# Four-block mixer and feed-forward network over 512 tokens of width 1024

A Trainium2 kernel in Tile, and a series of changes to it. Each change is traced through the code, then its result is given.

`run` loads eight `x` tiles of 128 features by 512 tokens, then calls `layer1` twice and `layer2` twice; each mixes tokens and applies feed-forward parts. `chunk` walks a recorded weight sequence, and `fetch` loads each chunk into a `raw` tile and splits it into `h` and `lo`, two chunks ahead of the matmuls, so that `dense` sums three products per block in PSUM. `Normed` holds the split activations in 16 tiles, a broadcast factor `rb` and a per-token factor `rt`. Norms use matmuls with `ones` for the mean square, `rstd` on VectorE and PE transposes in `bcast_rows`. Slots and semaphores come from the recorded reads and writes of each tile, and `in_order` adds order-only edges around the opening of `run`.

## The inputs

The reference program's inputs, by name, type and shape:

~~~text
x: float32 [1, 512, 1024]
norm_mix_pre: float32 [2, 1024]
norm_mix_post: float32 [2, 1024]
norm_mlp_pre: float32 [2, 1024]
norm_mlp_post: float32 [2, 1024]
w_in: float32 [2, 1024, 3200]
attn_rel_bias: float32 [2, 6, 257]
conv_w: float32 [2, 31, 256]
conv_b: float32 [2, 256]
conv_ln_g: float32 [2, 256]
conv_ln_b: float32 [2, 256]
w_out: float32 [2, 1024, 1024]
w_up: float32 [2, 1024, 4096]
w_down: float32 [2, 4096, 1024]
ffn1_norm_2: float32 [2, 1024]
ffn1_w_gate_2: float32 [2, 1024, 2816]
ffn1_w_up_2: float32 [2, 1024, 2816]
ffn1_w_down_2: float32 [2, 2816, 1024]
mix_norm_2: float32 [2, 1024]
w_in_2: float32 [2, 1024, 2354]
mla_q_norm_2: float32 [2, 256]
mla_w_uq_2: float32 [2, 256, 576]
mla_kv_norm_2: float32 [2, 128]
mla_w_ukv_2: float32 [2, 128, 768]
nsa_gate_bias_2: float32 [2, 18]
nsa_cmp_pos_k_2: float32 [2, 32, 64]
nsa_cmp_w1_k_2: float32 [2, 2048, 128]
nsa_cmp_w2_k_2: float32 [2, 128, 64]
nsa_cmp_pos_v_2: float32 [2, 32, 64]
nsa_cmp_w1_v_2: float32 [2, 2048, 128]
nsa_cmp_w2_v_2: float32 [2, 128, 64]
w_out_2: float32 [2, 1024, 1024]
ffn2_norm_2: float32 [2, 1024]
ffn2_w_gate_2: float32 [2, 1024, 2816]
ffn2_w_up_2: float32 [2, 1024, 2816]
ffn2_w_down_2: float32 [2, 2816, 1024]
final_norm_2: float32 [1024]
~~~

## The kernel

This version passes the check below. Parts that the changes do not touch are left out, as marked.

~~~python
from contextlib import ExitStack, contextmanager
import numpy as np
import concourse.bacc as bacc
import concourse.bass as bass
import concourse.tile as tile
from concourse import mybir
from concourse.bass_utils import run_bass_kernel_spmd
from concourse.masks import make_identity
F32 = mybir.dt.float32
F32R = mybir.dt.float32r
I32 = mybir.dt.int32
AF = mybir.ActivationFunctionType
ALU = mybir.AluOpType
AX = mybir.AxisListType
PSUM = bass.MemoryType.PSUM
T = 512
D = 1024
KD = D // 128
NEG = -1e30
EPS = 1e-6
HALVES = ((0, 256), (256, 512))
FULL = ((0, 512),)
# ... lines 23 to 30 left out
RAW_BUFS = 3
W_BUFS = 4
AHEAD = 2
WARM = 9
SLOTS = 50
MIX1 = dict(b=6, v=8, c=2)
MIX2 = dict(b=6, v=4, w=4, c=2, x=1)
FFN = dict(a=26)
BANKS = dict(d=3, s=2, t=2, o=1)
LAGS = dict(rq=(1, 0, 2, 3), rk=(2, 1, 3, 2), conv=(0, 1, 0, 1), rg=(1, 2, 2, 1), ca=(0, 2, 1, 1), cg=(0, 2, 0, 2),
# ... lines 41 to 49 left out
CONV_STEP = 2
HEAD1 = 4
HEAD2 = 2
HEAD_STEPS = 2
CHAIN = 2
FACTOR_LAG = 4
# ... lines 56 to 96 left out
    def __init__(self):
        self.chunks, self.pos, self.seq = [], {}, []
# ... lines 99 to 107 left out
    def lin(self, name, l, kname, cols):
        self.add(((kname, l, k), len(cols), (name, l, np.arange(128 * k, 128 * k + 128), cols)) for k in range(KD))
class Blank:
    def __getattr__(self, name):
        return self
    def __call__(self, *args, **kwargs):
        return self
    __getitem__ = __enter__ = __call__
    def __exit__(self, *args):
        return False
PAIRS = [(p, h) for p in range(3) for h in range(2)]
JOBS = dict(
# ... lines 120 to 124 left out
def _order(kinds):
    todo = {k: iter(v) for k, v in JOBS.items()}
    return [(k,) + next(todo[k]) for k in kinds.split()]
# ... lines 128 to 135 left out
def _plan():
# ... lines 137 to 139 left out
    def down(key, name, l, part):
        p.add((key + (l, f, o), 128, (name, l, rr(f), rr(o))) for o in range(8) for f in range(*part))
# ... lines 142 to 179 left out
    return p
def _pack_weights(chunks, inputs):
    w = np.zeros((len(chunks), 128, 1024), np.float32)
    for i, (n, parts) in enumerate(chunks):
# ... lines 184 to 194 left out
VEC = {}
def _vec_cols():
    n = 0
    def put(key, cols):
        nonlocal n
        VEC[key] = (n, cols)
        n += cols
# ... lines 202 to 216 left out
NVEC = _vec_cols()
def _pack_vec(inp):
    v = np.zeros((128, NVEC), np.float32)
    def put(key, a):
        o, n = VEC[key]
        v[:, o:o + n] = a
# ... lines 223 to 239 left out
def _bias_master(rel_bias):
    p = np.arange(128)[:, None]
    c = np.arange(512)[None, :]
    idx = np.clip(p + 384 - c, -128, 128) + 128
    m = rel_bias[:, :, idx]
    m[:, :, np.broadcast_to((c >= 448) & (p < 64), idx.shape)] = NEG
    return np.ascontiguousarray(m.astype(np.float32, copy=False))
# ... lines 247 to 267 left out
    def rope(rot):
        h = rot // 2
        fr = (f(500000.0) ** (-np.arange(h, dtype=f) / f(h))).astype(f)
        a = (pos[None, :] * fr[:, None]).astype(f).astype(np.float64)
        return np.concatenate([np.cos(a)] * 2, 0), np.concatenate([-np.sin(a), np.sin(a)], 0)
# ... lines 273 to 288 left out
CONSTS = ("ident", "one1", "m256", "m64", "tri", "neg1", "identr", "smask", "vec", "cmpv")
class Normed:
    def __init__(self, prog):
        self.hi, self.lo = ([prog.R(n) for _ in range(KD)] for n in ("hh", "hl"))
        self.rb, self.rt = prog.S(s="rb"), prog.SM("rt")
class Prog:
    def __init__(self, nc, tc, es, A, out, plan):
        self.nc, self.tc, self.A, self.out, self.plan = nc, tc, A, out, plan
        P = lambda n, b, **k: es.enter_context(tc.tile_pool(name=n, bufs=b, **k))
        self.cst = P("cst", 1)
        self.small = P("small", 24)
        self.rawp = P("raw", RAW_BUFS)
        self.wp = P("wts", W_BUFS)
        self.slots = P("s", SLOTS)
        self.dram = P("dram", 8, space=bass.MemoryType.DRAM)
        self.pools = {}
        self.ps = {t: P("ps_" + t, b, space=PSUM) for t, b in BANKS.items()}
        self.n = 0
        self.turn = 0
        self.pending, self.after = iter(()), iter(())
        self.eng = ENG0
        self.cur, self.loaded, self.live = -1, 0, {}
        self.asked, self.raws = 0, {}
        self.record = not plan.seq
        if not self.record:
            self.consts()
        else:
            self.__dict__.update(dict.fromkeys(CONSTS, nc))
            self.ones = dict.fromkeys((1024, 256, 128), nc)
    def phase(self, name, **bufs):
        es = ExitStack()
        self.pools = {t: es.enter_context(self.tc.tile_pool(name=self.nm(name + t), bufs=b)) for t, b in bufs.items()}
        return es
    def nm(self, s):
        self.n += 1
        return f"{s}_{self.n}"
    def S(self, dt=F32, s="t"):
        return self.slots.tile([128, 512], dt, tag="s", name=self.nm(s))
    def R(self, s="r"):
        return self.S(F32R, s)
    def AR(self, s="a"):
        return self.pools["a"].tile([128, 512], F32R, tag="a", name=self.nm(s))
    def big(self, dt=F32, s="big"):
        return self.pools["b"].tile([128, 1280], dt, tag="b", name=self.nm(s))
    def V(self, s="v"):
        return self.pools["v"].tile([128, 384], F32, tag="v", name=self.nm(s))
    def W(self, s="w"):
        return self.pools["w"].tile([128, 256], F32, tag="w", name=self.nm(s))
    def SM(self, s="sm"):
        return self.small.tile([128, 32], F32, tag="sm", name=self.nm(s))
    def bank(self, t, w):
        return self.ps[t].tile([128, w], F32, tag=t, name=self.nm("p" + t))
    def pd(self, w=512):
        return self.bank("d", w)
    def psc(self, w=512):
        return self.bank("s", w)
    def ptr(self, w=512):
        return self.bank("t", w)
    def po(self, w=512):
        return self.bank("o", w)
    def pf(self, w=512):
        turns = "".join(t * b for t, b in BANKS.items())
        self.turn = (self.turn + 1) % len(turns)
        return self.bank(turns[self.turn], w)
    @contextmanager
    def in_order(self, last, names):
        if self.record:
            yield
            return
        seen = self.nc.cur_bb.bb.instructions
        n, engines = len(seen), [getattr(mybir.EngineType, e) for e in names.split()]
        yield
        for i in list(seen[n:]):
            if i.engine not in engines:
                continue
            if i.engine in last:
                self.tc.add_manual_dep(i, last[i.engine], mybir.DependencyInfo(
                    mybir.DependencyClass.NoSync, mybir.DependencyReason.DATA), reason="in_order")
            last[i.engine] = i.name
    def consts(self):
        nc, A = self.nc, self.A
        def c(nm, shape, dt=F32):
            return self.cst.tile(shape, dt, tag=nm, name=nm)
        self.ident = c("ident", [128, 128])
        make_identity(nc, self.ident)
        self.ones = {}
        for d in (1024, 256, 128):
            self.ones[d] = c(f"ones{d}", [128, 1])
            nc.vector.memset(self.ones[d], 1.0 / d)
        self.one1 = c("one1", [128, 1])
        nc.vector.memset(self.one1, 1.0)
        self.m256 = c("m256", [128, 128])
        nc.vector.memset(self.m256, 1.0 / 256)
        self.m64 = c("m64", [128, 128])
        nc.vector.memset(self.m64, 0.0)
        nc.vector.memset(self.m64[0:64, 0:64], 1.0 / 64)
        nc.vector.memset(self.m64[64:128, 64:128], 1.0 / 64)
        self.tri = c("tri", [128, 128], F32R)
        nc.gpsimd.memset(self.tri.bitcast(F32), -1.0)
        nc.gpsimd.affine_select(self.tri, self.tri, pattern=[[-1, 128]], compare_op=ALU.is_ge,
                                fill=0.0, base=0, channel_multiplier=1)
        self.neg1 = c("neg1", [128, 128], F32R)
        nc.gpsimd.memset(self.neg1.bitcast(F32), -1.0)
        self.identr = c("identr", [128, 128], F32R)
        nc.vector.tensor_copy(self.identr, self.ident)
        self.smask = c("smask", [128, 128], F32R)
        nc.gpsimd.memset(self.smask.bitcast(F32), NEG)
        nc.gpsimd.affine_select(self.smask, self.smask, pattern=[[-1, 128]], compare_op=ALU.is_ge,
                                fill=0.0, base=0, channel_multiplier=1)
        nc.scalar.activation(c("warm", [128, 1]), self.one1, AF.Copy)
        ps = self.po(128)
        for _ in range(WARM):
            nc.tensor.matmul(ps, self.m256, self.m256, start=True, stop=True)
        self.vec = c("vec", [128, NVEC])
        self.cmpv = c("cmpv", [128, 4])
    def late_consts(self):
        if not self.record:
            self.nc.sync.dma_start(self.cmpv, self.A["cmpv"])
    def v(self, key, l, j=0, n=1):
        o, _ = VEC[key, l]
        return self.vec[:, o + j:o + j + n]
    def chunk(self, c):
        nc, seq = self.nc, self.plan.seq
        recent = seq[max(0, self.cur + 1 - W_BUFS):self.cur + 1]
        if c not in recent:
            self.cur += 1
            if self.record:
                seq.append(c)
            assert seq[self.cur] == c
        self.fetch(self.cur + 1 + AHEAD)
        return self.live[c]
    def fetch_raw(self, end):
        seq = self.plan.seq
        while self.asked < min(end, len(seq)):
            i = seq[self.asked]
            self.asked += 1
            n = self.plan.chunks[i][0]
            raw = self.raws[i] = self.rawp.tile([128, 1024], F32, tag="raw", name=self.nm("raw"))
            self.nc.sync.dma_start(raw[:, :n], self.A["w"][i][:, :n])
    def fetch(self, end):
        nc, seq = self.nc, self.plan.seq
        while self.loaded < min(end, len(seq)):
            i = seq[self.loaded]
            self.loaded += 1
            self.fetch_raw(self.loaded)
            raw = self.raws.pop(i)
            n = self.plan.chunks[i][0]
            h = self.wp.tile([128, 1024], F32R, tag="wh", name=self.nm("wh"))
            lo = self.wp.tile([128, 1024], F32R, tag="wl", name=self.nm("wl"))
            nc.scalar.activation(h[:, :n], raw[:, :n], AF.Copy)
            eng = nc.gpsimd if self.eng["wlo"] == "g" else nc.vector
            eng.tensor_tensor(lo[:, :n], raw[:, :n], h[:, :n].bitcast(F32), op=ALU.subtract)
            self.live[i] = (h, lo, raw)
    def blk(self, key):
        c, o, w = self.plan.pos[key]
        h, lo, _ = self.chunk(c)
        return h[:, o:o + w], lo[:, o:o + w]
    def blk_raw(self, key):
        c, o, w = self.plan.pos[key]
        return self.chunk(c)[2][:, o:o + w]
    def dense(self, ps, keys, rh, rl, t0=0, t1=512, first=True, last=True):
        mm, n = self.nc.tensor.matmul, len(keys)
        for j, key in enumerate(keys):
            h, lo = self.blk(key)
            mm(ps, h, rh[j][:, t0:t1], start=first and j == 0, stop=False)
            mm(ps, h, rl[j][:, t0:t1], start=False, stop=False)
            mm(ps, lo, rh[j][:, t0:t1], start=False, stop=last and j == n - 1)
    def lin(self, name, l, hd, bank=None):
        ps = (bank or self.pd)()
        self.dense(ps, [(name, l, k) for k in range(KD)], hd.hi, hd.lo)
        return ps
    def lin_tok(self, name, l, hd, width, tt, banks, sink):
        mm = self.nc.tensor.matmul
        ps = {t: b(width) for t, b in zip(tt, banks)}
        for k in range(KD):
# ... lines 464 to 469 left out
            self.step()
        def end():
            for t in tt:
                sink(t, ps[t], hd.rt[:, t:t + 1])
        return end
    def scaled(self, ps, hd, s="sc"):
        t = self.S(s=s)
        self.nc.vector.tensor_tensor(t, ps, hd.rb, op=ALU.mult)
        return t
    def open_mix(self, tok, names, l, hd, sink, halves):
        name, width = tok
        ps, ends = [self.pd() for _ in names], []
        for t0, t1 in HALVES if halves else FULL:
            ends.append(self.lin_tok(name, l, hd, width, range(t0 // 128, t1 // 128),
                                     (self.psc, self.pd) if halves and t0 == 0 else (self.psc, self.ptr) * 2, sink))
            for p, nm in zip(ps, names):
                self.dense(p[:, t0:t1], [(nm, l, k) for k in range(KD)], hd.hi, hd.lo, t0, t1)
                self.step()
            self.drain()
        for end in ends:
            end()
        return ps
    def copy(self, kind, dst, src, scale=None):
        nc, e = self.nc, self.eng[kind]
        if e == "a":
            nc.scalar.activation(dst, src, AF.Identity, scale=1.0 if scale is None else scale)
        elif scale is None:
            (nc.vector if e == "v" else nc.gpsimd).tensor_copy(dst, src)
        else:
            (nc.vector if e == "v" else nc.gpsimd).tensor_scalar(dst, src, scale, None, op0=ALU.mult)
    def hi(self, dst, src, scale=1.0):
        self.nc.scalar.activation(dst, src, AF.Copy, scale=scale)
    def lo(self, dst, src, hi, scale=None):
        if scale is None:
            self.nc.vector.tensor_tensor(dst, src, hi.bitcast(F32), op=ALU.subtract)
        else:
            self.nc.vector.scalar_tensor_tensor(dst, src, scale, hi.bitcast(F32), op0=ALU.mult, op1=ALU.subtract)
    def split(self, src, scale=None, s="sp"):
        h, l = self.R(s + "h"), self.R(s + "l")
        self.hi(h, src, 1.0 if scale is None else scale)
        self.lo(l, src, h, scale)
        return h, l
    def movings(self, src, scale=None):
# ... lines 513 to 521 left out
        return out
    def qk(self, ps, st, mv, c, stop=True):
        m, lo = mv
        self.nc.tensor.matmul(ps, st, m[:, c], start=True, stop=False)
        self.nc.tensor.matmul(ps, st, lo[:, c], start=False, stop=stop)
    def still(self, src, half, scale=None):
        a, b = slice(64 * half, 64 * half + 64), slice(64 - 64 * half, 128 - 64 * half)
        s = self.R("st")
        self.hi(s[a], src[a], 1.0 if scale is None else scale)
        self.lo(s[b], src[a], s[a], scale)
        return s
    def rstd(self, pc, n):
        nc = self.nc
        v, y, a = (self.SM(x)[:, :n] for x in "vya")
        yi = y.bitcast(I32)
        nc.vector.tensor_scalar(v, pc, EPS, None, op0=ALU.add)
# ... lines 538 to 540 left out
            nc.vector.tensor_tensor(a, y, y, op=ALU.mult)
            nc.vector.scalar_tensor_tensor(a, a, -0.5, v, op0=ALU.mult, op1=ALU.mult)
            nc.vector.scalar_tensor_tensor(y, a, 1.5, y, op0=ALU.add, op1=ALU.mult)
        return y
    def bcast_rows(self, y, nt, g, bank=None):
        nc = self.nc
        bt = self.S(s="bt")
        nc.vector.tensor_copy(
            bt[:, :nt * 128].rearrange("p (n r) -> p n r", n=nt * g),
            y.rearrange("p (n o) -> p n o", o=1).to_broadcast([128, nt * g, 128 // g]))
        rb = (bank or self.ptr)(nt * 128)
        for t in range(nt):
            s = slice(128 * t, 128 * t + 128)
            nc.tensor.transpose(rb[:, s], bt[:, s], self.ident)
        return rb
    def mean_rstd(self, accs, d, t0=0, t1=512, bank=None):
        nc, nt = self.nc, (t1 - t0) // 128
        pc = (bank or self.ptr)(nt)
        for t in range(nt):
            for i, acc in enumerate(accs):
                nc.tensor.matmul(pc[:, t:t + 1], acc[:, t0 + 128 * t:t0 + 128 * t + 128], self.ones[d],
                                 start=i == 0, stop=i == len(accs) - 1)
        return self.rstd(pc, nt)
    def rms_bcast(self, accs, d, t0=0, t1=512, bank=None):
        return self.bcast_rows(self.mean_rstd(accs, d, t0, t1, bank), (t1 - t0) // 128, 1, bank)
    def add_sq(self, acc, x, first):
        nc = self.nc
        if first:
            nc.scalar.activation(acc, x, AF.Square)
            return
        t = self.S(s="sq")
        w = t[:, :acc.shape[-1]]
        nc.scalar.activation(w, x, AF.Square)
        nc.vector.tensor_tensor(acc, acc, w, op=ALU.add)
    def gained(self, x, g, hd, k, t0=0, t1=512):
        s, g = slice(t0, t1), g[:, k:k + 1]
        self.nc.scalar.activation(hd.hi[k][:, s], x[:, s], AF.Identity, scale=g)
        self.nc.vector.scalar_tensor_tensor(hd.lo[k][:, s], x[:, s], g, hd.hi[k][:, s].bitcast(F32),
                                            op0=ALU.mult, op1=ALU.subtract)
    def factor_parts(self, hd, accs, lag=0):
        for _ in range(lag):
            yield
        y = self.mean_rstd(accs, 1024, bank=self.po)
        self.nc.vector.tensor_copy(hd.rt[:, 0:4], y)
        yield
        yield
        self.nc.scalar.activation(hd.rb, self.bcast_rows(y, 4, 1, self.po), AF.Copy)
    def factor(self, hd, accs):
        for _ in self.factor_parts(hd, accs):
            pass
    def softmax(self, scores, master, gate=None, negated=True):
        nc = self.nc
        st = self.SM("st")
        P = self.big(s="P")
        P = [P[:, o:o + 128 * (qt + 1)] for qt, o in enumerate((0, 128, 384, 768))]
# ... lines 596 to 621 left out
    KOFF = (0, 512, 896, 1152)
    def key_parts(self, t):
        return [t[:, o:o + 512 - 128 * kt] for kt, o in enumerate(self.KOFF)]
# ... lines 625 to 636 left out
    def pipeline(self, jobs):
        going = []
        def advance():
            for entry in list(going):
                kind, job, stage, wait = entry
                if wait:
                    entry[3] -= 1
                elif next(job, self) is self:
                    going.remove(entry)
                else:
                    entry[2:] = stage + 1, (LAGS.get(kind, ()) + (0,) * 32)[stage + 1]
        for kind, job in jobs:
            advance()
            next(job)
            going.append([kind, job, 0, (LAGS.get(kind, ()) + (0,))[0]])
        while going:
            advance()
    def pv(self, po, v, o, pts, start=True, stop=True):
        for kt in range(4):
            for i, pt in enumerate(pts):
                a = 64 * i
                self.nc.tensor.matmul(po[a:a + 64, 128 * kt:512], v[kt][:, o + a:o + a + 64], pt[kt],
                                      start=start and kt == 0, stop=stop and kt == 3, skip_group_check=True)
    def mix1(self, l, hd, halves):
        nc, A = self.nc, self.A
        mm = nc.tensor.matmul
        mix = {}
        rv, av = {}, {}
        def v_sink(dst):
            def sink(t, ps, r):
                dst[t] = self.V("v")
                self.copy("av", dst[t], ps, r)
            return sink
        def rotated(nm, p):
            ps = opened.pop(nm) if p == 0 else self.lin(("w_in", nm, p), l, hd)
            j = 2 * (nm == "rk")
            raw, sw, ct, sn = self.scaled(ps, hd), self.S(s="sw"), self.S(s="ct"), self.S(s="sn")
            for a, b in ((0, 32), (32, 0), (64, 96), (96, 64)):
                nc.sync.dma_start(sw[a:a + 32], raw[b:b + 32])
            nc.sync.dma_start(ct, A["ret"][p, j])
            nc.sync.dma_start(sn, A["ret"][p, j + 1])
            yield
            nc.vector.tensor_tensor(raw, raw, ct, op=ALU.mult)
            nc.vector.tensor_tensor(sw, sw, sn, op=ALU.mult)
            nc.vector.tensor_tensor(raw, raw, sw, op=ALU.add)
            if nm == "rq":
                rot["q", p] = self.movings(raw)
            else:
                rot["k", p] = [self.still(raw, i) for i in range(2)]
        rot, ys, pts = {}, {}, {}
        def retention(p, half):
# ... lines 688 to 698 left out
            for kt in range(4):
                nc.gpsimd.affine_select(pt[kt][:, 0:128], pt[kt][:, 0:128], pattern=[[1, 128]],
                                        compare_op=ALU.is_ge, fill=0.0, base=0, channel_multiplier=-1)
            pts[p, half] = pt
            yield
            if half == 0:
                return
            po = self.po()
            self.pv(po, rv, 128 * p, [pts.pop((p, i)) for i in range(2)])
            y = ys[p] = self.S(s="y")
            self.copy("y", y, po)
            yield
            mu = self.ptr()
            mm(mu, self.m64, y, start=True, stop=True)
            nc.vector.tensor_tensor(y, y, mu, op=ALU.subtract)
            sq = self.S(s="sq")
            nc.scalar.activation(sq, y, AF.Square)
            yield
            pc = self.ptr(8)
            for t in range(4):
                mm(pc[:, 2 * t:2 * t + 2], sq[:, 128 * t:128 * t + 128], self.m64[:, 0:128:64], start=True, stop=True)
            rb = self.bcast_rows(self.rstd(pc, 8), 4, 2)
            nc.vector.tensor_tensor(y, y, rb, op=ALU.mult)
        def gate_ret(p):
            ps = self.lin(("w_in", "rg", p), l, hd)
# ... lines 724 to 731 left out
        def conv_gate(p):
            ps = self.lin(("w_in", "cg", p), l, hd)
            th[p] = self.scaled(ps, hd)
            nc.scalar.activation(th[p], th[p], AF.Tanh, scale=0.5)
            nc.vector.scalar_tensor_tensor(th[p], th[p], 1.0, hd.rb, op0=ALU.add, op1=ALU.mult)
            yield
        def conv_in(p):
            ps = self.lin(("w_in", "ca", p), l, hd)
            y = cy[p] = self.pools["c"].tile([128, 544], F32, tag="cy", name=self.nm("cy"))
            nc.gpsimd.memset(y[:, 0:30], 0.0)
            nc.vector.scalar_tensor_tensor(y[:, 30:542], ps, 0.5, th.pop(p), op0=ALU.mult, op1=ALU.mult)
            yield
# ... lines 744 to 779 left out
        def values():
            self.lin_tok(("w_in", "av"), l, hd, 384, range(4), (self.pd, self.pd, self.psc, self.ptr), v_sink(av))()
            yield
        aq, ak = {}, {}
        def att_q(p):
            ps = self.lin(("w_in", "aq", p), l, hd)
            ps = self.scaled(ps, hd)
            aq[p] = [self.still(ps, i, 0.125) for i in range(2)]
            yield
        def att_k(p):
            ps = self.lin(("w_in", "ak", p), l, hd)
            ak[p] = self.movings(self.scaled(ps, hd))
            yield
        def attention(p, half):
# ... lines 794 to 796 left out
            def scores(qt, ps):
                self.qk(ps, q[:, 128 * qt:128 * qt + 128], k, slice(0, 128 * (qt + 1)))
# ... lines 799 to 802 left out
            po = self.po()
            self.pv(po, av, 128 * p, [pts.pop((p, i)) for i in range(2)])
            mix[p] = self.split(po, s="ma")
        f = []
        def out(o):
            ps = self.pd()
            self.dense(ps, [("wo1", l, k, o) for k in WOUT1_A], [mix[k][0] for k in WOUT1_A],
                       [mix[k][1] for k in WOUT1_A])
            f.append(self.S(s="f"))
            nc.scalar.activation(f[o], ps, AF.Copy)
            yield
        opened = dict(zip(("rq", "rk"), self.open_mix((("w_in", "rv"), 384), [("w_in", "rq", 0), ("w_in", "rk", 0)],
                                                      l, hd, v_sink(rv), halves)))
        kinds = dict(rq=lambda p: rotated("rq", p), rk=lambda p: rotated("rk", p), cg=conv_gate, ca=conv_in,
                     ret=retention, conv=conv, rg=gate_ret, av=values, aq=att_q, ak=att_k, att=attention, wo=out)
        self.pipeline((job[0], kinds[job[0]](*job[1:])) for job in ORDER1)
        return mix, f
    def tail(self, keys_of, rh, rl, sink, done, halves):
        for t0, t1 in HALVES if halves else FULL:
            for i, o in enumerate(range(8) if t0 == 0 else reversed(range(8))):
                ps = self.pf(t1 - t0)
                self.dense(ps, keys_of(o), rh, rl, t0, t1)
                sink(i, o, ps, t0, t1)
                self.step()
            self.drain()
            self.pending = done(t0, t1)
        if not halves:
            self.drain()
    def step(self):
        next(self.pending, None)
    def drain(self):
        for _ in self.pending:
            pass
        self.pending, self.after = self.after, iter(())
    def post_norm1(self, xs, f, g_post, g_next):
        nc = self.nc
        acc, last, acc2, hd = self.S(s="acc"), self.S(s="last"), self.S(s="acc2"), Normed(self)
        def sink(i, o, ps, t0, t1):
            s = slice(t0, t1)
            nc.vector.tensor_tensor(f[o][:, s], ps, f[o][:, s], op=ALU.add)
            if i < 7:
                self.add_sq(acc[:, s], f[o][:, s], i == 0)
            else:
                nc.scalar.activation(last[:, s], f[o][:, s], AF.Square)
        def done(t0, t1):
            s = slice(t0, t1)
            y = self.mean_rstd([acc, last], 1024, t0, t1)
            yield
            yield
            rb = self.bcast_rows(y, (t1 - t0) // 128, 1)
            yield
            for o in range(8):
                nc.vector.scalar_tensor_tensor(f[o][:, s], f[o][:, s], g_post[:, o:o + 1], rb,
                                               op0=ALU.mult, op1=ALU.mult)
                nc.vector.tensor_tensor(xs[o][:, s], xs[o][:, s], f[o][:, s], op=ALU.add)
                self.gained(xs[o], g_next, hd, o, t0, t1)
                self.add_sq(acc2[:, s], xs[o][:, s], o == 0)
                if o % CHAIN == CHAIN - 1:
                    yield
            if t1 == 512:
                self.after = self.factor_parts(hd, [acc2], FACTOR_LAG)
        return sink, done, hd
    def residual2(self, xs, scale, g_next, final=False):
        nc = self.nc
        acc = self.S(s="acc")
        hd = None if final else Normed(self)
        def sink(i, o, ps, t0, t1):
            s = slice(t0, t1)
            nc.vector.scalar_tensor_tensor(xs[o][:, s], ps, scale, xs[o][:, s], op0=ALU.mult, op1=ALU.add)
            if not final:
                self.gained(xs[o], g_next, hd, o, t0, t1)
            self.add_sq(acc[:, s], xs[o][:, s], i == 0)
        def done(t0, t1):
            s = slice(t0, t1)
            if not final:
                self.factor(hd, [acc])
                return
            rb = self.rms_bcast([acc], 1024, t0, t1)
            yield
            for k in range(KD):
                t = self.S(s="out")
                nc.vector.scalar_tensor_tensor(t[:, s], xs[k][:, s], g_next[:, k:k + 1], rb,
                                               op0=ALU.mult, op1=ALU.mult)
                nc.sync.dma_start(self.out[k][:, s], t[:, s])
                yield
        return sink, done, hd
    def ffn(self, parts, head, names, l, hd, evict, partial):
        act = {}
        n = len(parts)
        def up(i):
            self.act = self.R if i == n - 1 else self.AR
            todo = list(range(*parts[i]))
            first = todo[:head] if i == 0 else []
            banks = {(nm, f): self.pf() for f in first for nm in names}
            if first:
                for b, ps in banks.items():
                    self.dense(ps[:, 0:256], [(b, l, k) for k in range(KD)], hd.hi, hd.lo, 0, 256)
                    for _ in range(HEAD_STEPS):
                        self.step()
                self.drain()
                for k in range(KD):
                    for b, ps in banks.items():
                        self.dense(ps[:, 256:512], [(b, l, k)], hd.hi[k:], hd.lo[k:], 256, 512, k == 0, k == KD - 1)
                    self.step()
                self.drain()
            for f in todo:
                act[f] = evict(*[banks[nm, f] if f in first else self.lin((nm, f), l, hd, bank=self.pf)
                                 for nm in names])
        def down(i, last=False):
            fs = range(*parts[i])
            args = (lambda o: [(("d", names[0]), l, f, o) for f in fs]), [act[f][0] for f in fs], [act[f][1] for f in fs]
            if last:
                return args
            for o in range(8):
                ps = self.pf()
                self.dense(ps, args[0](o), *args[1:])
                partial(i, o, ps)
            for f in fs:
                del act[f]
        for i in range(n - 2):
            up(i), down(i)
        up(n - 2), up(n - 1), down(n - 2)
        return down(n - 1, True)
    def layer1(self, l, xs, hd, g_after, halves):
        nc = self.nc
        with self.phase("mixa", **MIX1):
            self.eng = ENG1
            mix, f = self.mix1(l, hd, halves)
            sink, done, hd = self.post_norm1(xs, f, self.v("norm_mix_post", l, 0, 8), self.v("norm_mlp_pre", l, 0, 8))
            self.tail(lambda o: [("wo1", l, k, o) for k in WOUT1_B], [mix[k][0] for k in WOUT1_B],
                      [mix[k][1] for k in WOUT1_B], sink, done, True)
        with self.phase("ffna", **FFN):
            self.eng = ENG0
            f = [None] * 8
            def evict(ps):
                r = self.S(s="relu")
                nc.vector.scalar_tensor_tensor(r, ps, 0.0, hd.rb, op0=ALU.max, op1=ALU.mult)
                nc.scalar.activation(r, r, AF.Square)
                h, lo = self.act("ah"), self.act("al")
                self.hi(h, r)
                self.lo(lo, r, h)
                return h, lo
            def partial(i, o, ps):
                if i == 0:
                    f[o] = self.S(s="f")
                    nc.scalar.activation(f[o], ps, AF.Copy)
                else:
                    nc.vector.tensor_tensor(f[o], ps, f[o], op=ALU.add)
            args = self.ffn(PARTS1, HEAD1, ["up"], l, hd, evict, partial)
            sink, done, after = self.post_norm1(xs, f, self.v("norm_mlp_post", l, 0, 8), g_after)
            self.tail(*args, sink, done, True)
        return after
    def ffn2(self, i, l, xs, hd, g_after, head, final=False):
        nc = self.nc
        def evict(pg, pu):
            g, u, th, h, lo = self.scaled(pg, hd), self.S(s="u"), self.S(s="th"), self.act("ah"), self.act("al")
            nc.vector.scalar_tensor_tensor(u, pu, 0.5, hd.rb, op0=ALU.mult, op1=ALU.mult)
            nc.scalar.activation(th, g, AF.Tanh, scale=0.5)
            nc.vector.scalar_tensor_tensor(g, th, 1.0, g, op0=ALU.add, op1=ALU.mult)
            nc.vector.tensor_tensor(g, g, u, op=ALU.mult)
            self.hi(h, g)
            self.lo(lo, g, h)
            return h, lo
        def partial(_, o, ps):
            nc.vector.scalar_tensor_tensor(xs[o], ps, 0.5, xs[o], op0=ALU.mult, op1=ALU.add)
        with self.phase("ffnb", **FFN):
            self.eng = ENG0
            args = self.ffn(PARTS2, head, [f"g{i}", f"u{i}"], l, hd, evict, partial)
            sink, done, after = self.residual2(xs, 0.5, g_after, final)
            self.tail(*args, sink, done, final)
        return after
    def mix2(self, l, hd, xs, kept):
        nc = self.nc
        mix, sv, nx, cx = {}, {}, {}, {}
        opened = {p: {} for p in range(2)}
        opened[0] = dict(zip("kq", self.open_mix((("w_in_2", "sv"), 256), [("w_in_2", "sbk", 0), ("w_in_2", "sbq", 0)],
                                                 l, hd, self.values_to(sv), False)))
        def stick_in(nm, p):
            opened[p][nm[2]] = self.lin(("w_in_2", nm, p), l, hd)
            self.stick_side(opened[p], nm[2], hd)
            yield
        def values():
            nx["v"] = {}
            self.lin_tok(("w_in_2", "nv"), l, hd, 256, range(4), (self.pd, self.pd, self.psc, self.ptr),
                         self.values_to(nx["v"]))()
            yield
        def out(o):
            if o == 0:
                for j in range(8):
                    xs[j] = self.S(s="x")
                    nc.sync.dma_start(xs[j], kept[j])
            ps = self.pd()
            self.dense(ps, [("wo2", l, k, o) for k in WOUT2_A], [mix[k][0] for k in WOUT2_A],
                       [mix[k][1] for k in WOUT2_A])
            nc.vector.tensor_tensor(xs[o], ps, xs[o], op=ALU.add)
            yield
# ... lines 999 to 1010 left out
    def values_to(self, dst):
        def sink(t, ps, r):
            dst[t] = self.W("v")
            self.copy("sv", dst[t], ps, r)
        return sink
    def stick_side(self, opened, nm, hd):
        ps = self.scaled(opened[nm], hd)
        opened[nm] = [self.still(ps, half) for half in range(2)] if nm == "k" else self.movings(ps, 0.125)
    def stick(self, hd, mix, sv, p, opened):
        nc = self.nc
        mm = nc.tensor.matmul
        if p == 0:
            self.stick_side(opened, "k", hd)
            self.stick_side(opened, "q", hd)
        ks, qs = opened["k"], opened["q"]
        sp = [[self.key_parts(self.big(F32R, "sp")) for _ in "hl"] for _ in range(2)]
        def first(kt):
            n, zs = 512 - 128 * kt, []
            for half in range(2):
                ps = (self.psc, self.ptr)[half]()
                z = ps[:, :n]
                self.qk(z, ks[half][:, 128 * kt:128 * kt + 128], qs[half], slice(128 * kt, 512))
                e = self.S(s="e")[:, :n]
                i = nc.scalar.activation(e, z, AF.Abs)
                if p == 0 and kt == 3 and half == 0:
                    with self.tc.issue_after(i.ins):
                        i = nc.scalar.preload_act_table_set("natural_log_exp_and_others")
                    with self.tc.issue_after(i.ins):
                        nc.scalar.activation(e, e, AF.Exp, scale=-1.0)
                else:
                    nc.scalar.activation(e, e, AF.Exp, scale=-1.0)
                nc.scalar.activation(e, e, AF.Ln, bias=self.one1)
                nc.vector.scalar_tensor_tensor(e, z, 0.0, e, op0=ALU.max, op1=ALU.add)
                nc.gpsimd.affine_select(e[:, 0:128], e[:, 0:128], pattern=[[1, 128]], compare_op=ALU.is_gt,
                                        fill=0.0, base=0, channel_multiplier=-1)
                h, lo = sp[half][0][kt], sp[half][1][kt]
                self.copy("sph", h, e)
                self.lo(lo, e, h)
                zs.append(ps)
            return zs
        def second(kt, zs):
            n = 512 - 128 * kt
            for half, ps in enumerate(zs):
                for j in range(3, kt - 1, -1):
                    w = self.tri if j == kt else self.neg1
                    for t in sp[half]:
                        mm(ps[:, 128 * (j - kt):n], w, t[j], start=False, stop=False, skip_group_check=True)
                mm(ps[:, 0:128], self.identr, self.smask, start=False, stop=True, skip_group_check=True)
                a[kt, half] = self.S(s="a")[:, :n]
                self.last_exp = nc.scalar.activation(a[kt, half], ps[:, :n], AF.Exp)
        def third(kt):
            if kt == 3:
                a["po"] = self.po()
            po = a["po"]
            for half in range(2):
                r = slice(64 * half, 64 * half + 64)
                o = 128 * p + 64 * half
                mm(po[r, 128 * kt:512], sv[kt][:, o:o + 64], a.pop((kt, half)), start=kt == 3, stop=kt == 0,
                   skip_group_check=True)
        a, zs = {}, first(3)
        for kt in (2, 1, 0):
# ... lines 1072 to 1102 left out
    def misc(self, l, hd, cx):
# ... lines 1104 to 1126 left out
        cx["gates"] = self.pools["c"].tile([128, 4, 18], F32, tag="gates", name=self.nm("gates"))
# ... lines 1128 to 1173 left out
        def scores(qt, ps):
            n, s = 128 * (qt + 1), slice(128 * qt, 128 * qt + 128)
            mm(ps, qh[0:96, s], kh[0:96, :n], start=True, stop=False)
            mm(ps, qh[0:96, s], kl[0:96, :n], start=False, stop=False)
            mm(ps, ql[0:96, s], kh[0:96, :n], start=False, stop=True)
# ... lines 1179 to 1185 left out
    def nsa_in(self, l, hd, nx, nm, p=None):
# ... lines 1187 to 1213 left out
        else:
# ... lines 1215 to 1217 left out
            x = nx["x"][nm[0]] = self.pools["x"].tile([128, 2, 2, 512], F32R, tag="x", name=self.nm("xs"))
# ... lines 1219 to 1335 left out
        def scores(qt, ps):
            self.qk(ps, q[:, 128 * qt:128 * qt + 128], k, slice(0, 128 * (qt + 1)))
# ... lines 1338 to 1348 left out
    def layer2(self, l, xs, hd, g_after, final):
        nc = self.nc
        hd = self.ffn2(1, l, xs, hd, self.v("mix_norm_2", l, 0, 8), 0 if l else HEAD2)
        with self.phase("mixb", **MIX2):
            self.eng = ENG2
            kept = []
            for t in xs:
                kept.append(self.dram.tile([128, 512], F32, tag="xd", name=self.nm("xd")))
                nc.sync.dma_start(kept[-1], t)
            mix = self.mix2(l, hd, xs, kept)
            sink, done, hd = self.residual2(xs, 1.0, self.v("ffn2_norm_2", l, 0, 8))
            self.tail(lambda o: [("wo2", l, k, o) for k in WOUT2_B], [mix[k][0] for k in WOUT2_B],
                      [mix[k][1] for k in WOUT2_B], sink, done, False)
        return self.ffn2(2, l, xs, hd, g_after, 0, final)
    def run(self):
        nc = self.nc
        xs, hd, acc = [self.S(s="x") for _ in range(KD)], Normed(self), self.S(s="acc")
        g = self.v("norm_mix_pre", 0, 0, 8)
        def load(k, t0, t1):
            nc.sync.dma_start(xs[k][:, t0:t1], self.A["x"][k][:, t0:t1])
        def use(k, t0, t1):
            self.gained(xs[k], g, hd, k, t0, t1)
            self.add_sq(acc[:, t0:t1], xs[k][:, t0:t1], k == 0)
        (a, b), (c, d) = HALVES
        last = {}
        with self.in_order(last, "SP Activation DVE"):
            load(0, a, b)
            if not self.record:
                nc.sync.dma_start(self.vec, self.A["vec"])
            for k in range(KD):
                if 0 < k < KD - 1:
                    load(k, a, b)
                if k == KD - 2:
                    load(k + 1, a, b)
                if k % 2 == 0:
                    self.fetch(1 + k // 2)
                use(k, a, b)
        with self.in_order(last, "SP"):
            for k in range(KD):
                load(k, c, d)
                if k % 4 == 3:
                    self.fetch_raw(5 + k // 4)
                use(k, c, d)
            self.late_consts()
        self.factor(hd, [acc])
        hd = self.layer1(0, xs, hd, self.v("norm_mix_pre", 1, 0, 8), False)
        hd = self.layer1(1, xs, hd, self.v("ffn1_norm_2", 0, 0, 8), True)
        hd = self.layer2(0, xs, hd, self.v("ffn1_norm_2", 1, 0, 8), False)
        self.layer2(1, xs, hd, self.v("final_norm_2", 0, 0, 8), True)
        self.drain()
def _arrays(inputs, plan):
    t = _tables()
    return {
        "w": _pack_weights(plan.chunks, inputs),
        "vec": _pack_vec(inputs),
        "bias": _bias_master(inputs["attn_rel_bias"]),
        "x": np.ascontiguousarray(inputs["x"][0].T.reshape(KD, 128, T)),
        **t,
    }
def kernel(**inputs):
# ... lines 1409 to 1412 left out
    A = {k: nc.dram_tensor(f"in_{k}", v.shape, mybir.dt.from_np(v.dtype), kind="ExternalInput").ap()
         for k, v in arrays.items()}
    out = nc.dram_tensor("out", (KD, 128, T), F32, kind="ExternalOutput").ap()
# ... lines 1416 to 1421 left out
~~~

## The check

Each version is built for the chip and then run in the instruction-level simulator with its race detector on. The run must end, and the outputs must be finite and agree with the reference within bounds. A version can fail by a data race (a PSUM bank conflict among them), a semaphore race, a deadlock, NaN or inf, wrong values, a read of memory that it has not written, or a refusal by the build. The simulator fills memory that was never written with NaN and refuses most reads of bytes that still belong to an earlier tile. Tile gives a tile its slot at its first write; tiles of one tag take their slots in the order in which the code first writes them, while other ready work may be reordered; a deadlock over slots is found when the kernel is built.

## Change 1, to the kernel above

~~~diff
--- before.py
+++ after.py
@@ -544,14 +544,15 @@
         return y
     def bcast_rows(self, y, nt, g, bank=None):
         nc = self.nc
-        bt = self.S(s="bt")
-        nc.vector.tensor_copy(
-            bt[:, :nt * 128].rearrange("p (n r) -> p n r", n=nt * g),
-            y.rearrange("p (n o) -> p n o", o=1).to_broadcast([128, nt * g, 128 // g]))
         rb = (bank or self.ptr)(nt * 128)
+        if g > 1:
+            bt = self.S(s="bt")
+            nc.vector.tensor_copy(
+                bt[:, :nt * 128].rearrange("p (n r) -> p n r", n=nt * g),
+                y.rearrange("p (n o) -> p n o", o=1).to_broadcast([128, nt * g, 128 // g]))
         for t in range(nt):
             s = slice(128 * t, 128 * t + 128)
-            nc.tensor.transpose(rb[:, s], bt[:, s], self.ident)
+            nc.tensor.transpose(rb[:, s], bt[:, s] if g > 1 else y[:, t:t + 1].to_broadcast([128, 128]), self.ident)
         return rb
     def mean_rstd(self, accs, d, t0=0, t1=512, bank=None):
         nc, nt = self.nc, (t1 - t0) // 128
@@ -667,6 +668,12 @@
                 dst[t] = self.V("v")
                 self.copy("av", dst[t], ps, r)
             return sink
+        def centred(t, ps, r):
+            v_sink(rv)(t, ps, r)
+            v, m = rv[t].rearrange("p (h d) -> p h d", d=64), self.SM("vm")[:, 0:6]
+            nc.vector.tensor_reduce(m, v, axis=AX.X, op=ALU.add)
+            nc.vector.scalar_tensor_tensor(v, m.rearrange("p (h o) -> p h o", o=1).to_broadcast([128, 6, 64]), -1.0 / 64,
+                                           v, op0=ALU.mult, op1=ALU.add)
         def rotated(nm, p):
             ps = opened.pop(nm) if p == 0 else self.lin(("w_in", nm, p), l, hd)
             j = 2 * (nm == "rk")
@@ -708,9 +715,6 @@
             y = ys[p] = self.S(s="y")
             self.copy("y", y, po)
             yield
-            mu = self.ptr()
-            mm(mu, self.m64, y, start=True, stop=True)
-            nc.vector.tensor_tensor(y, y, mu, op=ALU.subtract)
             sq = self.S(s="sq")
             nc.scalar.activation(sq, y, AF.Square)
             yield
@@ -834,7 +838,7 @@
         for _ in self.pending:
             pass
         self.pending, self.after = self.after, iter(())
-    def post_norm1(self, xs, f, g_post, g_next):
+    def post_norm1(self, xs, f, g_post, g_next, late):
         nc = self.nc
         acc, last, acc2, hd = self.S(s="acc"), self.S(s="last"), self.S(s="acc2"), Normed(self)
         def sink(i, o, ps, t0, t1):
@@ -856,8 +860,13 @@
                                                op0=ALU.mult, op1=ALU.mult)
                 nc.vector.tensor_tensor(xs[o][:, s], xs[o][:, s], f[o][:, s], op=ALU.add)
                 self.gained(xs[o], g_next, hd, o, t0, t1)
+                if not late:
+                    self.add_sq(acc2[:, s], xs[o][:, s], o == 0)
+                if o % CHAIN == CHAIN - 1:
+                    yield
+            for o in range(8 if late else 0):
                 self.add_sq(acc2[:, s], xs[o][:, s], o == 0)
-                if o % CHAIN == CHAIN - 1:
+                if o % 4 == 3:
                     yield
             if t1 == 512:
                 self.after = self.factor_parts(hd, [acc2], FACTOR_LAG)
@@ -928,7 +937,8 @@
         with self.phase("mixa", **MIX1):
             self.eng = ENG1
             mix, f = self.mix1(l, hd, halves)
-            sink, done, hd = self.post_norm1(xs, f, self.v("norm_mix_post", l, 0, 8), self.v("norm_mlp_pre", l, 0, 8))
+            sink, done, hd = self.post_norm1(xs, f, self.v("norm_mix_post", l, 0, 8), self.v("norm_mlp_pre", l, 0, 8),
+                                             True)
             self.tail(lambda o: [("wo1", l, k, o) for k in WOUT1_B], [mix[k][0] for k in WOUT1_B],
                       [mix[k][1] for k in WOUT1_B], sink, done, True)
         with self.phase("ffna", **FFN):
@@ -949,7 +959,7 @@
                 else:
                     nc.vector.tensor_tensor(f[o], ps, f[o], op=ALU.add)
             args = self.ffn(PARTS1, HEAD1, ["up"], l, hd, evict, partial)
-            sink, done, after = self.post_norm1(xs, f, self.v("norm_mlp_post", l, 0, 8), g_after)
+            sink, done, after = self.post_norm1(xs, f, self.v("norm_mlp_post", l, 0, 8), g_after, False)
             self.tail(*args, sink, done, True)
         return after
     def ffn2(self, i, l, xs, hd, g_after, head, final=False):
@@ -977,6 +987,8 @@
         opened = {p: {} for p in range(2)}
         opened[0] = dict(zip("kq", self.open_mix((("w_in_2", "sv"), 256), [("w_in_2", "sbk", 0), ("w_in_2", "sbq", 0)],
                                                  l, hd, self.values_to(sv), False)))
+        for nm in "kq":
+            self.stick_side(opened[0], nm, hd)
         def stick_in(nm, p):
             opened[p][nm[2]] = self.lin(("w_in_2", nm, p), l, hd)
             self.stick_side(opened[p], nm[2], hd)
@@ -1019,9 +1031,6 @@
     def stick(self, hd, mix, sv, p, opened):
         nc = self.nc
         mm = nc.tensor.matmul
-        if p == 0:
-            self.stick_side(opened, "k", hd)
-            self.stick_side(opened, "q", hd)
         ks, qs = opened["k"], opened["q"]
         sp = [[self.key_parts(self.big(F32R, "sp")) for _ in "hl"] for _ in range(2)]
         def first(kt):
~~~

The change drops `bt` from `bcast_rows` for `g == 1`, removes the `mu` subtraction from `retention`, adds `centred`, delays some squares in `post_norm1`, and calls `stick_side` earlier. Two things are to be checked: whether `y` has zero mean over each head when `retention` squares it, and whether the broadcast of `y[:, t:t + 1]` gives `transpose` the values that `bt` held.

`retention` copies `po` into `y` and now goes straight to `nc.scalar.activation(sq, y, AF.Square)`. The product with `self.m64`, whose 64-row blocks hold 1/64, and the subtraction of `mu` are gone. `po` is linear in `rv` through `v[kt][:, o + a:o + a + 64]`, so a head's 64 rows of `y` are sure of zero mean only if the matching 64 columns of `rv` have it. `rv` is filled by the sink given to `open_mix`, and that call still reads `l, hd, v_sink(rv), halves)))`. `v_sink` only scales by `r`; `centred` is defined, but this call does not pass it. `y` therefore keeps its head mean.

For `g == 1`, `bt` held `y[p, t]` in columns 128t to 128t + 127. The view `y[:, t:t + 1].to_broadcast([128, 128])` names that same element 128 times, so `transpose` gets equal values. `retention` passes `g` = 2 and still uses `bt`.

The fault is the first place alone: `rstd(pc, 8)` receives a mean square instead of a variance, and the uncentred `y` is scaled by it in both `layer1` calls.

Verdict: it gives wrong values.

Result: the version gave wrong values.

~~~text
output 0 (1, 512, 1024): relative error 2.134e-01 (under 2e-2 is asked for); farthest at (0, 396, 374): -6.071600914001465 for 5.453103542327881
~~~

## Change 2, to the kernel above

~~~diff
--- before.py
+++ after.py
@@ -430,9 +430,9 @@
         while self.loaded < min(end, len(seq)):
             i = seq[self.loaded]
             self.loaded += 1
-            self.fetch_raw(self.loaded)
-            raw = self.raws.pop(i)
             n = self.plan.chunks[i][0]
+            raw = self.rawp.tile([128, 1024], F32, tag="raw", name=self.nm("raw"))
+            nc.sync.dma_start(raw[:, :n], self.A["w"][i][:, :n])
             h = self.wp.tile([128, 1024], F32R, tag="wh", name=self.nm("wh"))
             lo = self.wp.tile([128, 1024], F32R, tag="wl", name=self.nm("wl"))
             nc.scalar.activation(h[:, :n], raw[:, :n], AF.Copy)
~~~

The change makes `fetch` allocate and load its own `raw` tile, while `run` keeps its calls to `fetch_raw`. Two things are to be checked: whether the `raw` tiles that `fetch_raw` loads in `run` give back their slots under `RAW_BUFS = 3`, and whether each `raw` tile from `fetch` holds its chunk until `h`, `lo` and any `blk_raw` reader have used it.

`run` calls `self.fetch_raw(5 + k // 4)` at `k` = 3 and `k` = 7. `asked` starts at 0 and `fetch` no longer advances it, so these calls load five tiles and then one, for the first six chunks. With `raw = self.raws.pop(i)` deleted, each has one accessor, its own DMA, and gives its slot back when that lands. Ahead of them stand the four `raw` tiles from `fetch` with ends 1 to 4. Their copies into `h` and subtractions into `lo` write tags of 4 slots, so these wait for no matmul. They belong to the first `in_order` block, and every SP edge points to an earlier instruction. The slots come back.

The new tile reads the same `self.A["w"][i][:, :n]`, and `self.live[i] = (h, lo, raw)` makes a `blk_raw` reader an accessor that holds the slot. `chunk` asks for `self.fetch(self.cur + 1 + AHEAD)`: the current chunk and two ahead are three tiles for `RAW_BUFS = 3`. From the seventh chunk on, `fetch_raw(self.loaded)` also loaded exactly one tile at this point, so the order there is unchanged.

Verdict: it passes the check.

Result: the version passed the check.

## Change 3, to the kernel above

~~~diff
--- before.py
+++ after.py
@@ -667,6 +667,12 @@
                 dst[t] = self.V("v")
                 self.copy("av", dst[t], ps, r)
             return sink
+        def centred(t, ps, r):
+            v_sink(rv)(t, ps, r)
+            v, m = rv[t].rearrange("p (h d) -> p h d", d=64), self.SM("vm")[:, 0:6]
+            nc.vector.tensor_reduce(m, v, axis=AX.X, op=ALU.add)
+            nc.vector.scalar_tensor_tensor(v, m.rearrange("p (h o) -> p h o", o=1).to_broadcast([128, 6, 64]), -1.0 / 64,
+                                           v, op0=ALU.mult, op1=ALU.add)
         def rotated(nm, p):
             ps = opened.pop(nm) if p == 0 else self.lin(("w_in", nm, p), l, hd)
             j = 2 * (nm == "rk")
@@ -708,9 +714,6 @@
             y = ys[p] = self.S(s="y")
             self.copy("y", y, po)
             yield
-            mu = self.ptr()
-            mm(mu, self.m64, y, start=True, stop=True)
-            nc.vector.tensor_tensor(y, y, mu, op=ALU.subtract)
             sq = self.S(s="sq")
             nc.scalar.activation(sq, y, AF.Square)
             yield
@@ -812,7 +815,7 @@
             nc.scalar.activation(f[o], ps, AF.Copy)
             yield
         opened = dict(zip(("rq", "rk"), self.open_mix((("w_in", "rv"), 384), [("w_in", "rq", 0), ("w_in", "rk", 0)],
-                                                      l, hd, v_sink(rv), halves)))
+                                                      l, hd, centred, halves)))
         kinds = dict(rq=lambda p: rotated("rq", p), rk=lambda p: rotated("rk", p), cg=conv_gate, ca=conv_in,
                      ret=retention, conv=conv, rg=gate_ret, av=values, aq=att_q, ak=att_k, att=attention, wo=out)
         self.pipeline((job[0], kinds[job[0]](*job[1:])) for job in ORDER1)
@@ -834,7 +837,7 @@
         for _ in self.pending:
             pass
         self.pending, self.after = self.after, iter(())
-    def post_norm1(self, xs, f, g_post, g_next):
+    def post_norm1(self, xs, f, g_post, g_next, late):
         nc = self.nc
         acc, last, acc2, hd = self.S(s="acc"), self.S(s="last"), self.S(s="acc2"), Normed(self)
         def sink(i, o, ps, t0, t1):
@@ -856,8 +859,13 @@
                                                op0=ALU.mult, op1=ALU.mult)
                 nc.vector.tensor_tensor(xs[o][:, s], xs[o][:, s], f[o][:, s], op=ALU.add)
                 self.gained(xs[o], g_next, hd, o, t0, t1)
+                if not late:
+                    self.add_sq(acc2[:, s], xs[o][:, s], o == 0)
+                if o % CHAIN == CHAIN - 1:
+                    yield
+            for o in range(8 if late else 0):
                 self.add_sq(acc2[:, s], xs[o][:, s], o == 0)
-                if o % CHAIN == CHAIN - 1:
+                if o % 4 == 3:
                     yield
             if t1 == 512:
                 self.after = self.factor_parts(hd, [acc2], FACTOR_LAG)
@@ -865,19 +873,23 @@
     def residual2(self, xs, scale, g_next, final=False):
         nc = self.nc
         acc = self.S(s="acc")
+        last = self.S(s="last") if final else None
         hd = None if final else Normed(self)
         def sink(i, o, ps, t0, t1):
             s = slice(t0, t1)
             nc.vector.scalar_tensor_tensor(xs[o][:, s], ps, scale, xs[o][:, s], op0=ALU.mult, op1=ALU.add)
             if not final:
                 self.gained(xs[o], g_next, hd, o, t0, t1)
-            self.add_sq(acc[:, s], xs[o][:, s], i == 0)
+            if final and i == 7:
+                nc.scalar.activation(last[:, s], xs[o][:, s], AF.Square)
+            else:
+                self.add_sq(acc[:, s], xs[o][:, s], i == 0)
         def done(t0, t1):
             s = slice(t0, t1)
             if not final:
                 self.factor(hd, [acc])
                 return
-            rb = self.rms_bcast([acc], 1024, t0, t1)
+            rb = self.rms_bcast([acc, last], 1024, t0, t1)
             yield
             for k in range(KD):
                 t = self.S(s="out")
@@ -928,7 +940,8 @@
         with self.phase("mixa", **MIX1):
             self.eng = ENG1
             mix, f = self.mix1(l, hd, halves)
-            sink, done, hd = self.post_norm1(xs, f, self.v("norm_mix_post", l, 0, 8), self.v("norm_mlp_pre", l, 0, 8))
+            sink, done, hd = self.post_norm1(xs, f, self.v("norm_mix_post", l, 0, 8), self.v("norm_mlp_pre", l, 0, 8),
+                                             True)
             self.tail(lambda o: [("wo1", l, k, o) for k in WOUT1_B], [mix[k][0] for k in WOUT1_B],
                       [mix[k][1] for k in WOUT1_B], sink, done, True)
         with self.phase("ffna", **FFN):
@@ -949,7 +962,7 @@
                 else:
                     nc.vector.tensor_tensor(f[o], ps, f[o], op=ALU.add)
             args = self.ffn(PARTS1, HEAD1, ["up"], l, hd, evict, partial)
-            sink, done, after = self.post_norm1(xs, f, self.v("norm_mlp_post", l, 0, 8), g_after)
+            sink, done, after = self.post_norm1(xs, f, self.v("norm_mlp_post", l, 0, 8), g_after, False)
             self.tail(*args, sink, done, True)
         return after
     def ffn2(self, i, l, xs, hd, g_after, head, final=False):
@@ -977,6 +990,8 @@
         opened = {p: {} for p in range(2)}
         opened[0] = dict(zip("kq", self.open_mix((("w_in_2", "sv"), 256), [("w_in_2", "sbk", 0), ("w_in_2", "sbq", 0)],
                                                  l, hd, self.values_to(sv), False)))
+        for nm in "kq":
+            self.stick_side(opened[0], nm, hd)
         def stick_in(nm, p):
             opened[p][nm[2]] = self.lin(("w_in_2", nm, p), l, hd)
             self.stick_side(opened[p], nm[2], hd)
@@ -1019,9 +1034,6 @@
     def stick(self, hd, mix, sv, p, opened):
         nc = self.nc
         mm = nc.tensor.matmul
-        if p == 0:
-            self.stick_side(opened, "k", hd)
-            self.stick_side(opened, "q", hd)
         ks, qs = opened["k"], opened["q"]
         sp = [[self.key_parts(self.big(F32R, "sp")) for _ in "hl"] for _ in range(2)]
         def first(kt):
~~~

The change centres `rv` per head in place of the `mu` subtraction, delays squares in `post_norm1`, adds `last` to the final `residual2`, and moves the first `stick_side` calls into `mix2`. Two things are to be checked: whether centring `rv` leaves `y` with zero mean over each head, and whether the tiles `stick_side` now makes earlier fit in `SLOTS` until `stick` reads them.

`centred` views `rv[t]`, 384 wide, as 6 heads of 64, sums each head into `m`, and writes `m * (-1/64) + v` back. In `pv`, rows `a` to `a + 64` of `po` come from columns `o + a` to `o + a + 64`, with `o` = 128p and `a` = 0 or 64: one head exactly. A weighted sum over keys of zero-mean rows has zero mean, so `mu` would be zero up to rounding.

After `open_mix`, `hd` holds 17 slots, and the old `x` tiles have had their last read in the stores to `kept`. `stick_side` keeps two tiles from `still` and, since `qk` unpacks `m, lo` per half, at most four for `q`. That makes 23 of 50; the two `scaled` tiles go back at once. `stick` then reads `opened["k"]` and `opened["q"]`.

The late squares finish `acc2` before `factor_parts` is set. In the final `residual2`, `acc` takes `i` 0 to 6 and `last` takes 7, in both halves; `hd` is None there, so `last` takes one slot where the other calls take 17. `mean_rstd` adds both per column; the Trainium skill's page "PSUM — Partial Sum Buffer" says a starting matmul clears bits, not data, so finished columns survive.

Verdict: it passes the check.

Result: the version passed the check.

## Change 4, on top of change 2

~~~diff
--- before.py
+++ after.py
@@ -308,7 +308,6 @@
         self.pending, self.after = iter(()), iter(())
         self.eng = ENG0
         self.cur, self.loaded, self.live = -1, 0, {}
-        self.asked, self.raws = 0, {}
         self.record = not plan.seq
         if not self.record:
             self.consts()
@@ -351,15 +350,15 @@
         self.turn = (self.turn + 1) % len(turns)
         return self.bank(turns[self.turn], w)
     @contextmanager
-    def in_order(self, last, names):
+    def in_order(self):
         if self.record:
             yield
             return
         seen = self.nc.cur_bb.bb.instructions
-        n, engines = len(seen), [getattr(mybir.EngineType, e) for e in names.split()]
+        n, last = len(seen), {}
         yield
         for i in list(seen[n:]):
-            if i.engine not in engines:
+            if i.engine == mybir.EngineType.PE:
                 continue
             if i.engine in last:
                 self.tc.add_manual_dep(i, last[i.engine], mybir.DependencyInfo(
@@ -417,14 +416,6 @@
             assert seq[self.cur] == c
         self.fetch(self.cur + 1 + AHEAD)
         return self.live[c]
-    def fetch_raw(self, end):
-        seq = self.plan.seq
-        while self.asked < min(end, len(seq)):
-            i = seq[self.asked]
-            self.asked += 1
-            n = self.plan.chunks[i][0]
-            raw = self.raws[i] = self.rawp.tile([128, 1024], F32, tag="raw", name=self.nm("raw"))
-            self.nc.sync.dma_start(raw[:, :n], self.A["w"][i][:, :n])
     def fetch(self, end):
         nc, seq = self.nc, self.plan.seq
         while self.loaded < min(end, len(seq)):
@@ -1370,26 +1361,22 @@
             self.gained(xs[k], g, hd, k, t0, t1)
             self.add_sq(acc[:, t0:t1], xs[k][:, t0:t1], k == 0)
         (a, b), (c, d) = HALVES
-        last = {}
-        with self.in_order(last, "SP Activation DVE"):
+        with self.in_order():
             load(0, a, b)
             if not self.record:
                 nc.sync.dma_start(self.vec, self.A["vec"])
             for k in range(KD):
-                if 0 < k < KD - 1:
+                if k:
                     load(k, a, b)
-                if k == KD - 2:
-                    load(k + 1, a, b)
                 if k % 2 == 0:
                     self.fetch(1 + k // 2)
                 use(k, a, b)
-        with self.in_order(last, "SP"):
             for k in range(KD):
                 load(k, c, d)
-                if k % 4 == 3:
-                    self.fetch_raw(5 + k // 4)
+                if k == 0:
+                    self.fetch(5)
+                    self.late_consts()
                 use(k, c, d)
-            self.late_consts()
         self.factor(hd, [acc])
         hd = self.layer1(0, xs, hd, self.v("norm_mix_pre", 1, 0, 8), False)
         hd = self.layer1(1, xs, hd, self.v("ffn1_norm_2", 0, 0, 8), True)
~~~

The change removes `fetch_raw`, puts both halves of the opening under one `in_order` covering every engine but PE, and calls `fetch(5)` in the second half. Two things are to be checked: whether the fifth `wh` and `wl` tiles can get slots under `W_BUFS = 4` without waiting on instructions ordered after them, and whether `raw` slots are released in an order the SP edges allow.

`fetch(5)` stands between `load(0, c, d)` and `use(0, c, d)`. On Activation the copy into the fifth `h` therefore precedes every write of `hd.hi[k][:, 256:512]` by `gained`, and `in_order`, which skips only PE, makes that order an edge. The calls with ends 1 to 4 have already taken all four `wh` slots. Each comes back only after the matmuls that read its `h`. In `layer1(0, ...)` with `halves` False, `open_mix` covers `FULL`: `lin_tok` gets `range(0, 4)` and `dense` reads `rh[j][:, 0:512]`, so a chunk's products need columns 256 to 512.

The circle closes: the fifth `h` waits for one slot of four; the slot waits for matmuls; the matmuls wait for `hd.hi[k][:, 256:512]`; that write waits by its edge for the fifth `h`. Zero slots are released where one is needed.

The fifth `raw` takes the slot of the second, whose copy and subtraction belong to the first half, so SP itself closes no circle. With its copy blocked, that tile keeps its slot; the sixth and seventh take the other two of `RAW_BUFS = 3`, and the eighth load stalls as well.

Verdict: it deadlocks.

Result: the version deadlocked.

~~~text
DeadlockException: Deadlock detected!
Tile wh_49_228 (needed by I-230, InstActivation from kernel.py::429) is waiting for a slot of tag 'wh' of pool 'wts' (bufs=4); all of that tag's slots are held by wh_30_158, wh_34_174, wh_39_192, wh_44_210.
Tile raw_79_454 (needed by I-455, InstDMACopy from kernel.py::426) is waiting for a slot of tag 'raw' of pool 'raw' (bufs=3); all of that tag's slots are held by raw_48_226, raw_73_394, raw_76_424.
If the tiles on a line above must be live at the same time, raise bufs= for their tag or give some of them another tag.
  line 1403, in kernel: with tile.TileContext(nc) as tc, ExitStack() as es:
~~~
